# A change to a kernel

A Trainium2 kernel in raw Bass. Each change is traced through the code before it is run; then its result is given, and at the end why.

## The inputs

From the reference program:

~~~python
D_MODEL = 1024
BATCH = 1
SEQ = 512
DEPTH = 1
D_MIX = D_MODEL
D_GROUP = D_MIX // 4
HEAD_DIM = 64
N_HEADS = D_GROUP // HEAD_DIM
Q_BLOCK = 128
RWKV_LORA = 32
CONV_WIDTH = 4
LRU_C = 8.0
RMS_EPS = 1e-6
GN_EPS = 64e-5
N_RWKV_SHIFT = 3 * D_GROUP + 2 * RWKV_LORA
N_IN = 14 * D_GROUP + N_HEADS + 2 * RWKV_LORA
DEPTH_2 = 2
GRID_W = 64
CTX_LEN = 256
N_MIXERS = 4
GROUP_W = D_MODEL // N_MIXERS
MIX_W = N_MIXERS * GROUP_W
N_FOURIER = GROUP_W // HEAD_DIM
N_DIFF = GROUP_W // HEAD_DIM
DIFF_QK = HEAD_DIM // 2
DIFF_V = HEAD_DIM
N_NA = GROUP_W // HEAD_DIM
NA_KH_MAX = 8
NA_KW = 16
N_GMLP = GROUP_W // HEAD_DIM
CHUNK = 128
D_FF = 2816
CONV_W = 3
ROPE_BASE = 10000.0
EPS = 1e-6
IN_W = GROUP_W + 3 * GROUP_W + 3 * GROUP_W + 2 * GROUP_W
_drawn_inputs = setup_inputs
def setup_inputs(seed=0):
    out = dict(first_inputs(seed))
    for name, value in second_inputs(seed + 1).items():
        if name != "x":
            out[name + "_2"] = value
    return out
def setup_inputs(seed=0):
    import zlib
    import numpy as np
    out = dict(_drawn_inputs(seed))
    spreads = {}
    factors = {'rwkv_w2': 8.0,
     'rwkv_a0': 4.527,
     'rwkv_a2': 4.866,
     'rwkv_k_k': 4.205,
     'rwkv_k_a': 3.335,
     'rwkv_ln_g': 4.309,
     'rwkv_ln_b': 8.0,
     'lru_b_a': 8.0,
     'lru_b_x': 8.0,
     'g_mix_2': 8.0,
     'g_ffn_2': 6.663,
     'diff_qn_2': 8.0,
     'diff_kn_2': 8.0,
     'diff_lam_2': 8.0,
     'diff_subln_2': 64.0,
     'na_qn_2': 8.0,
     'na_kn_2': 8.0,
     'na_rpb_2': 64.0,
     'gmlp_norm_2': 8.0,
     'gmlp_b_2': 8.0,
     'ffn_conv_b_2': 7.089}
    for name, (base, spread) in spreads.items():
        noise = np.random.default_rng([zlib.crc32(name.encode()), seed]).standard_normal(out[name].shape)
        drawn = base * np.exp(spread * noise) if base else spread * noise
        out[name] = jnp.asarray(drawn.astype(out[name].dtype))
    for name, factor in factors.items():
        out[name] = (out[name] * factor).astype(out[name].dtype)
    return out
~~~

## The kernel

This version passes the check below. Parts that the changes do not touch are left out, as marked.

~~~python
from contextlib import ExitStack
import numpy as np
import concourse.bass as bass
from concourse import mybir
F32 = mybir.dt.float32
F32R = mybir.dt.float32r
ALU = mybir.AluOpType
ACT = mybir.ActivationFunctionType
AX = mybir.AxisListType.X
ds = bass.ds
P = 128
D = 1024
KD = D // P
S = 512
C = 256
NT = S // P
CT = C // P
# ... lines 18 to 21 left out
R = 32
# ... lines 23 to 110 left out
        self.sem = ctx.enter_context(nc.semaphore(name))
        self.n = 0
        self.base = 0
    def up(self, instruction, by=1):
# ... lines 115 to 127 left out
    def _(e):
        e.drain().then_inc(K.met.sem, 1)
        e.wait_ge(K.met.sem, goal)
    @K.block.vector
    def _(e):
        e.drain().then_inc(K.met.sem, 1)
        e.wait_ge(K.met.sem, goal)
    @K.block.scalar
    def _(e):
        e.drain().then_inc(K.met.sem, 1)
        e.wait_ge(K.met.sem, goal)
    @K.block.gpsimd
    def _(e):
        e.drain().then_inc(K.met.sem, 1)
        e.wait_ge(K.met.sem, goal)
    K.met.n = goal
    start_phase(K)
def arena(K, ctx, name, shape, dtype=F32):
# ... lines 146 to 155 left out
    for _ in range(n):
        pe.matmul(bank[:, :], const(K, "ones"), K.cst[:, 0:S], start=True, stop=True)
def const(K, name, rows=slice(0, P)):
# ... lines 159 to 163 left out
def rounded(K, name, n=0):
    at = (("ident", "causal_add", "head_row").index(name) + n) * P
    return K.cst_round[:, at:at + P]
def prm(K, name, col=0, n=1, rows=slice(0, P)):
    a = PRM[name][0] + col
    return K.prm[rows, a:a + n]
def row(K, name, first=0, n=G):
    a = ROW[name][0] + first
    return K.rows_first[:, a:a + n] if a < ROWS_FIRST else K.rows[:, a - ROWS_FIRST:a - ROWS_FIRST + n]
def stream_weights(K, n_units):
    @K.block.sync
    def _(sp):
        for j in range(RING):
            if j == 1:
                for n in range(4):
                    sp.wait_ge(K.x_slice[n].sem, 16)
                sp.wait_ge(K.signals["loaded"].sem, 32)
            sp.dma_start(K.ring[:, j], K.w_units[j]).then_inc(K.slot_full[j].sem, 16)
        with sp.Fori(0, n_units // RING - 1) as i:
            for j in range(RING):
                sp.wait_ge(K.unit_used.sem, i * RING + j + 1)
                sp.dma_start(K.ring[:, j], K.w_units[ds(i * RING + (j + RING), 1)]
                             .rearrange("u p n -> (u p) n")).then_inc(K.slot_full[j].sem, 16)
        for u in range(n_units - n_units % RING, n_units):
            sp.wait_ge(K.unit_used.sem, u - RING + 1)
            sp.dma_start(K.ring[:, u % RING], K.w_units[u]).then_inc(K.slot_full[u % RING].sem, 16)
# ... lines 190 to 253 left out
            if k >= 2:
                dve.wait_ge(high_ready.sem, high_ready.base + k - 1)
                low_ready.up(dve.tensor_tensor(dst[1][:, k - 2, :], t[:, k - 2, :], dst[0][:, k - 2, :].bitcast(F32),
                                               ALU.subtract))
            if k == 3:
                split_low(K, dve, 0, 3)
    return sums
def finish_norm(K, src, dst, parts, t, rstd, extra=None, warm=0, free=None):
    stat, rstd_ready, scaled, high_ready, low_ready = (K.signals[n] for n in (
        "stat", "rstd", "normed", "high_ready", "low_ready"))
    banks = (K.ps[0], K.ps[6])
    @K.block.tensor
    def _(pe):
        if free is not None:
            pe.wait_ge(*free)
        keep_warm(K, pe, K.ps[5], warm)
        for n, (c0, w, _, _, total, ready, last_two, _) in enumerate(parts):
            pe.wait_ge(K.signals["added"].sem, ready)
            pe.matmul(banks[n][:, 0:w], const(K, "ones"), total, start=True, stop=False)
            for i, (squares, squared) in enumerate(last_two):
                pe.wait_ge(K.signals["square"].sem, squared)
                mm = pe.matmul(banks[n][:, 0:w], const(K, "ones"), squares, start=False, stop=(i == 1))
            stat.up(mm)
        if extra is not None:
            pe.wait_ge(K.signals["added"].sem, extra[1])
            stat.up(pe.matmul(K.ps[7][:, :], const(K, "ones"), extra[0], start=True, stop=True))
        keep_warm(K, pe, K.ps[5], 3 - len(parts) - (extra is not None))
    @K.block.scalar
    def _(act):
        split_high(K, act, 0, 1)
        for n, (c0, w, _, shift, _, _, _, eps) in enumerate(parts):
            act.wait_ge(stat.sem, stat.base + n + 1)
            link(act, K.act_step, act.activation(rstd[:, c0:c0 + w], banks[n][:, 0:w], ACT.Ln, bias=eps[:, 0:1],
                                                 scale=1.0 / D))
            rstd_ready.up(act.activation(rstd[:, c0:c0 + w], rstd[:, c0:c0 + w], ACT.Exp, scale=-0.5))
            for k in range(KD):
                act.wait_ge(scaled.sem, scaled.base + n * KD + k + 1)
                high_ready.up(act.activation(dst[0][:, k, c0:c0 + w], t[:, k, c0:c0 + w], ACT.Identity, bias=shift(k)))
        if extra is not None:
            act.wait_ge(stat.sem, stat.base + len(parts) + 1)
            link(act, K.act_step, act.activation(extra[2], K.ps[7][:, :], ACT.Ln, bias=K.eps[:, 0:1], scale=1.0 / D))
            K.signals["extra_rstd"].up(act.activation(extra[2], extra[2], ACT.Exp, scale=-0.5))
    @K.block.vector
    def _(dve):
        split_low(K, dve, 0, 1)
        for n, (c0, w, gain, shift, _, _, _, _) in enumerate(parts):
            dve.wait_ge(rstd_ready.sem, rstd_ready.base + n + 1)
            for k in range(KD):
                scaled.up(dve.scalar_tensor_tensor(t[:, k, c0:c0 + w], src[:, k, c0:c0 + w], gain(k),
                                                   rstd[:, c0:c0 + w], ALU.mult, ALU.mult))
            for k in range(KD):
                dve.wait_ge(high_ready.sem, high_ready.base + n * KD + k + 1)
                high = dst[0][:, k, c0:c0 + w].bitcast(F32)
                low_ready.up(dve.scalar_tensor_tensor(dst[1][:, k, c0:c0 + w], t[:, k, c0:c0 + w],
                                                      shift(k), high, ALU.add, ALU.subtract))
def split_moving(K, src, dst, w, units=range(KD)):
    high_ready, low_ready = K.signals["high_ready"], K.signals["low_ready"]
    @K.block.scalar
    def _(act):
        for k in range(KD):
            high_ready.up(act.copy(dst[0][:, k, 0:w], src[:, units[k], 0:w]))
    @K.block.vector
    def _(dve):
        for k in range(KD):
            dve.wait_ge(high_ready.sem, high_ready.base + k + 1)
            low_ready.up(dve.tensor_tensor(dst[1][:, k, 0:w], src[:, units[k], 0:w], dst[0][:, k, 0:w].bitcast(F32),
                                           ALU.subtract))
def split_high(K, act, i, j, guard=True):
    q = K.unit + j
    act.wait_ge(K.slot_full[q % RING].sem, i * 16 + 16 * (q // RING + 1))
    if guard:
        act.wait_ge(K.unit_done.sem, i * RING + (K.unit_done.base + j - 1))
    act.copy(K.w_high[:, q % 2], K.ring[:, q % RING]).then_inc(K.high_split.sem, 1)
def split_low(K, dve, i, j):
    q = K.unit + j
    dve.wait_ge(K.high_split.sem, i * RING + (K.high_split.n + j))
    dve.tensor_tensor(K.w_low[:, q % 2], K.ring[:, q % RING], K.w_high[:, q % 2].bitcast(F32),
                      ALU.subtract).then_inc(K.unit_used.sem, 1)
def split_first(K):
    @K.block.scalar
# ... lines 334 to 339 stand in the diff
    K.unit_used.n += 1
def used_units(K, count, more):
    K.unit_used.n += count - 1 + more
    K.high_split.n += count - 1 + more
    K.unit_done.n += count
    K.unit += count
def weights(K, q, k):
    c = slice(k * P, k * P + P)
    return K.w_high[:, q % 2, c], K.w_low[:, q % 2, c]
def in_turns(eng, count, body, last_apart=False):
    turns, rest = divmod(count, RING)
    if last_apart:
        turns, rest = turns - 1, RING
    if turns:
        for j in range(RING):
            body(0, j)
    if turns == 2:
        for j in range(RING):
            body(1, j)
    elif turns > 2:
        with eng.Fori(1, turns) as i:
            for j in range(RING):
                body(i, j)
    for j in range(rest):
        body(turns, j)
def unit_part(K, pe, q, j, moving, s, pace=None, order=range(KD), between=None):
    bank, a, b = ((j, 0, S), (4 + j, S, S + C))[s]
    for n, k in enumerate(order):
        if n == 1 and between is not None:
            between(pe)
        if pace is not None:
            pe.wait_ge(K.signals["low_ready"].sem, pace + n + 1)
        mm = three_products(pe, K.ps[bank][:, 0:b - a], weights(K, q, k), tuple(m[:, k, a:b] for m in moving),
                            n == 0, n == KD - 1)
    return mm
def opening_part(K, pe, q, j, moving, s, part, pace=None):
    bank, a, b = ((j, 0, S), (4 + j, S, S + C))[s]
    ready = K.signals[("high_ready", "low_ready")[part]]
    for k in range(KD):
        if pace is not None:
            pe.wait_ge(ready.sem, pace[part] + k + 1)
        high, low = weights(K, q, k)
        mm = pe.matmul(K.ps[bank][:, 0:b - a], high, moving[part][:, k, a:b], start=(k == 0 and part == 0),
                       stop=(k == KD - 1 and part == 1), skip_group_check=True)
        if part == 0:
            mm = pe.matmul(K.ps[bank][:, 0:b - a], low, moving[part][:, k, a:b], start=False, stop=False,
                           skip_group_check=True)
    return mm
def open_latents(K, pe, q, moving, pace):
    pe.wait_ge(K.unit_used.sem, q + 1)
    opening_part(K, pe, q, 0, moving, 0, 0, pace)
    pe.wait_ge(K.unit_used.sem, q + 2)
    opening_part(K, pe, q + 1, 1, moving, 0, 0)
    return opening_part(K, pe, q, 0, moving, 0, 1, pace)
def open_context(K, pe, q, moving, pace):
    opening_part(K, pe, q, 0, moving, 1, 0, pace)
    return opening_part(K, pe, q, 0, moving, 1, 1, pace)
def project(K, count, with_ctx, evac_main, evac_ctx, moving, waits=None, paired=False, gather=None, beside=None,
            ctx_units=KD, order=range(KD), between=None):
    main_free, ctx_free, lat_done = (K.signals[n] for n in ("main_free", "ctx_free", "lat_done"))
    square, gathered, added = (K.signals[n] for n in ("square", "gathered", "added"))
    first = K.unit
    early_lat = gather is not None and with_ctx
    closed = sum(not entry[5] for entry in gather or ())
    @K.block.tensor
    def _(pe):
        def unit(i, j):
            q, opening = first + j, isinstance(i, int) and i == 0
            if paired and opening and j == 0:
                open_latents(K, pe, q, moving, waits[0])
                opening_part(K, pe, q + 1, 1, moving, 0, 1)
                open_context(K, pe, q, moving, waits[1]).then_inc(K.unit_done.sem, 1)
                return
            if paired and opening and j == 1:
                unit_part(K, pe, q, 1, moving, 1).then_inc(K.unit_done.sem, 1)
                return
            pe.wait_ge(K.unit_used.sem, i * RING + (q + 1))
            if not opening:
                pe.wait_ge(main_free.sem, i * RING + (j + main_free.base + 1 - RING))
                if with_ctx:
                    pe.wait_ge(ctx_free.sem, i * RING + (j + ctx_free.base + 1 - RING))
            paces = waits if waits and opening and j == 0 else (None, None)
            mm = unit_part(K, pe, q, j, moving, 0, paces[0], order, between if opening and j == 0 else None)
            if early_lat:
                lat_done.up(mm)
            if with_ctx and j < ctx_units:
                mm = unit_part(K, pe, q, j, moving, 1, paces[1], order)
            mm.then_inc(K.unit_done.sem, 1)
        in_turns(pe, count, unit)
# ... lines 429 to 464 left out
    def _(act):
        def take_squares(n):
            if n == KD - 1:
                act.wait_ge(added.sem, added.base + closed)
            elif n >= 3:
                act.wait_ge(gathered.sem, gathered.base + n - 2)
            for total, squares, src, scale, freed, _ in gather:
                if freed is not None:
                    act.wait_ge(freed.sem, freed.base + n + 1)
                square.up(act.activation(total if n == 0 else squares[:, n % 2, :], src(n), ACT.Square, scale=scale(n)))
        def unit(i, j):
            opening = isinstance(i, int) and i == 0
            if not (paired and opening and j == 0):
                split_high(K, act, i, j + 1)
            if gather is not None:
                take_squares(i * RING + j)
            elif with_ctx and j < ctx_units:
                act.wait_ge(K.unit_done.sem, i * RING + (j + K.unit_done.base + 1))
                evac_ctx(act, i * RING + j, K.ps[4 + j]).then_inc(ctx_free.sem, 1)
        in_turns(act, count, unit)
# ... lines 485 to 489 left out
def softmax_attention(K, items, neg_lam=None, beside=None, dve_beside=None, act_beside=None,
                      end=True, slots=2, follows=None, first=(None, None, None)):
# ... lines 492 to 646 left out
    def _(pe):
        for u in range(2):
            for n, m in enumerate(tiles):
                mm = pe.transpose(K.ps[u][:, n * P:n * P + P], y[:, m, u * P:u * P + P], const(K, "ident"))
            turned_up.up(mm)
    @K.block.vector
    def _(dve):
        for u in range(2):
            dve.wait_ge(turned_up.sem, turned_up.base + u + 1)
            put_done.up(put(dve, u, K.ps[u][:, 0:len(tiles) * P]))
# ... lines 657 to 683 left out
    softmax_attention(K, items, None, pe_beside, dve_beside, normal_act, end=False)
# ... lines 685 to 770 left out
def stick_breaking_attention(K, rooms, p, v, out, parts, put_forgetting):
# ... lines 772 to 895 left out
        split_high(K, act, 0, 0, guard=False)
        act.wait_ge(put.sem, put.base + H)
        high(TILE_ORDER[7])
    K.high_split.n += 1
# ... lines 900 to 959 left out
def recur_and_project(K, pairs, p, v, h, scratch, small, early, sums, token_rstd):
# ... lines 961 to 1016 left out
    def first_high(act, n):
        q = UNIT_AT[n]
        act.wait_ge(K.slot_full[q % RING].sem, 16 * (q // RING + 1))
        act.wait_ge(K.unit_done.sem, K.unit_done.base + n - 1)
        act.copy(K.w_high[:, n % 2], K.ring[:, q % RING]).then_inc(K.high_split.sem, 1)
    def first_low(dve, n):
        q = UNIT_AT[n]
        dve.wait_ge(K.high_split.sem, n + 1)
        dve.wait_ge(K.unit_used.sem, q)
        dve.tensor_tensor(K.w_low[:, n % 2], K.ring[:, q % RING], K.w_high[:, n % 2].bitcast(F32),
# ... lines 1027 to 1030 left out
    def _(pool):
        sig["padded"].up(pool.memset(p[:, :, 0:PAD], 0.0))
        K.loaded_late.up(pool.dma_start(lora, K.lora_dram), 16)
        pool.wait_ge(norm_low.sem, normed_x)
        K.loaded_late.up(pool.dma_start(lru_w, K.lru_w_dram.rearrange("p (a b) -> p a b", a=4)), 16)
    @K.block.tensor
    def _(pe):
        filler = [N_STEADY, 0]
        K.pairs_modulated, K.mods_summed, K.mods_copied = 0, sig["mods_summed"], sig["mods_copied"]
# ... lines 1040 to 1062 left out
        for j in range(N1T):
            pe.wait_ge(K.unit_used.sem, j + 1)
            for m in range(NT):
                for kk_ in range(2):
# ... lines 1067 to 1069 left out
                    mm = three_products(pe, K.ps[m][:, :], tuple(x[:, kt % EARLY, m * P:m * P + P] for x in early),
                                        (K.w_high[:, j % 2, c], K.w_low[:, j % 2, c]), kt == 0, kt == KD - 1)
# ... lines 1072 to 1243 left out
    def _(pool):
        for g in range(NT // 2):
            for lev in range(1, STEPS):
                for b in range(2):
                    n = g * STEPS + lev - 1
                    pool.wait_ge(taken.sem, taken.base + 2 * g + b + 1)
                    if n:
                        pool.wait_ge(m_up[b].sem, m_up[b].base + n)
                    mask = const(K, "level")[:, lev * HD:lev * HD + HD]
                    x_ready[b].up(pool.tensor_tensor(x_mat[b].rearrange("p e i t -> p (e i) t"),
                                                     a_mat[b][:, 0].rearrange("p e i t -> p (e i) t"), four(mask),
                                                     ALU.mult))
# ... lines 1256 to 1585 left out
    K.unit = K.unit_used.n = FIRST_ENTRIES
    K.high_split.n = N1T + len(ORDER)
# ... lines 1588 to 1590 left out
def modulation_pairs(K, pe, n):
    for _ in range(min(n, MOD_PAIRS - K.pairs_modulated)):
# ... lines 1593 to 1597 left out
        which = int(g >= MOD_PASS[0])
# ... lines 1599 to 1602 left out
        for u in range(2):
            pe.wait_ge(K.slot_full[(q + u) % RING].sem, 16 * ((q + u) // RING + 1))
            for kk in range(2):
                c = 2 * u + kk
                mm = pe.matmul(K.ps[7][MOD_ROWS * c:MOD_ROWS * c + MOD_ROWS, :],
                               K.cond[:, 4 * half + c, at:at + MOD_ROWS],
                               K.ring[:, (q + u) % RING, kk * S:kk * S + S], start=(row_group == half == 0),
# ... lines 1610 to 1648 left out
def modulated_norm(K, layer, which, with_ctx, h, t, rstd, sums, gain=None, eps=None, extra=None, warm=0, free=None):
    shift = 3 * KD * which
    parts = []
    for s, (c0, w) in enumerate(((0, S), (S, C))[:1 + with_ctx]):
# ... lines 1653 to 1664 left out
def job_parts(first, with_ctx_q):
    return [(first + i, c0, w) for i in range(4) for c0, w in ((0, S), (S, C))[:1 + (i < 2 or with_ctx_q)]]
# ... lines 1667 to 1695 left out
def token_projections(K, layer, ctx_out, p, v, uv, moving, rope, swapped_sin, sq, rs):
# ... lines 1697 to 1707 left out
    def _(pe):
        step = 0
        for b, tiles in enumerate(counts):
            for j in range(4):
                q = first + 4 * b + j
                pe.wait_ge(K.unit_used.sem, q + 1)
                for m in range(tiles):
# ... lines 1715 to 1722 left out
                    for kk in range(2):
                        k, c = 2 * j + kk, slice(kk * S, kk * S + S)
                        mm = three_products(pe, K.ps[m][:, :], tuple(x[:, k, m * P:m * P + P] for x in moving),
                                            (K.w_high[:, q % 2, c], K.w_low[:, q % 2, c]), k == 0, k == KD - 1)
# ... lines 1727 to 1772 left out
    def _(act):
        step, tile_count = 0, 0
        for b, tiles in enumerate(counts):
            for j in range(4):
                split_high(K, act, 0, 4 * b + j + 1)
                for m in range(tiles):
                    n = (step - 1) // 2
                    if step % 2 and n < len(jobs):
                        root(act, n, K.act_step)
                    step += 1
            for m in range(0 if b else NT, tiles):
                if m == tiles - 1:
                    act.wait_ge(K.unit_done.sem, base + 4 * b + 4)
                else:
                    act.wait_ge(tile_done.sem, tile_done.base + tile_count + m + 1)
                if b:
                    uv_out.up(act.activation(uv[:, m, :], K.ps[m][:, :], ACT.Gelu_apprx_tanh))
                else:
                    ctx_tile_out.up(act.copy(v[:, m, :], K.ps[m][:, :]))
            tile_count += tiles - 1
# ... lines 1793 to 1797 left out
def differential_attention(K, layer, ctx_out, p, v, y, h_parts, sq, rs):
# ... lines 1799 to 1844 left out
    def pe_beside(pe, t):
# ... lines 1846 to 1851 left out
        a, b = ((0, S), (S, S + C))[s]
# ... lines 1853 to 1886 left out
    def act_beside(act, t):
        n = done_piece(t)
        if n is not None and pieces[n][1] == 1:
            wait_piece(act, n)
            bank_free.up(act.copy(p[:, NK + pieces[n][0], S:S + C], bank[:, 0:C]))
# ... lines 1892 to 1908 left out
def neighbourhood_attention(K, layer, ctx_out, p, v, uv, y, y2, z, odd, bias, dft, ws, squares, stats, y_parts):
    items = []
    for tiles in (range(NT), range(NT, MT))[:1 + ctx_out]:
        for pair in range(H // 2):
            for m in tiles:
                for hd in (2 * pair, 2 * pair + 1):
# ... lines 1915 to 1917 left out
                    keys.append((p[r, NK + pair, S:S + C], len(local) * P, C))
                    q = p[r, NQ + pair, m * P:m * P + P]
                    items.append(dict(
                        scores=[[[(q, *part)] for part in keys]], kw=len(local) * P + C, tiles=[*local, NT, NT + 1],
# ... lines 1922 to 1928 left out
    parts = [(0, NT, S)] + ([(NT, MT, C)] if ctx_out else [])
# ... lines 1930 to 2052 left out
    softmax_attention(K, items, None, pe_beside, dve_beside, act_beside, slots=4, follows=K.signals["normed"], end=False)
# ... lines 2054 to 2068 left out
    def _(dve):
        for u in range(2):
            dve.wait_ge(turned_up.sem, turned_up.base + u + 1)
            ins = dve.tensor_copy(p[:, NK + u, 0:S].rearrange("p (r b c) -> p r b c", b=NT, c=16),
                                  in_blocks(K.ps[1 + u][:, :]))
            if not ctx_out:
                turned_out.up(ins)
        if ctx_out:
            dve.wait_ge(turned_up.sem, turned_up.base + 3)
            for u in range(2):
                turned_out.up(dve.tensor_copy(p[:, NK + u, S:S + C], K.ps[3][:, u * C:u * C + C]))
        for n in (6, 7):
            dve.wait_ge(high_ready.sem, high_ready.base + n - 5)
            out_low(K, dve, p, y_parts, OUT_ORDER[n], n_tiles * P)
    @K.block.scalar
    def _(act):
        for n in (6, 7):
            act.wait_ge(turned_out.sem, turned_out.base + n - 5)
            out_high(K, act, p, y_parts, OUT_ORDER[n], n_tiles * P)
    return turn_output
def feed_forward(K, layer, with_ctx, sums, out):
    W = S + C if with_ctx else S
    conv, gate_done = K.signals["conv"], K.signals["silu"]
    spans = [(0, S)] + ([(S, C)] if with_ctx else [])
# ... lines 2093 to 2096 left out
    with ExitStack() as ctx:
        hid = arena(K, ctx, "hidden", [P, KF, S + C])
        inner = ctx.enter_context(ExitStack())
        h = arena_pair(K, inner, "h", [P, KD, S + C])
        t_late = arena(K, inner, "conv_out", [P, 2, S + C])
        with ExitStack() as early:
            t_early = arena(K, early, "conv_out", [P, 2, S + C])
        mv = (arena_pair(K, inner, "hidden_part", [P, 2, S + C]), tuple(x[:, 0:2, :] for x in h))
# ... lines 2105 to 2112 left out
        def _(pe):
            def unit(i, j):
                q, opening = first + j, isinstance(i, int) and i == 0
                if opening and j == 0:
                    mm = open_latents(K, pe, q, h, waits[0])
                    if with_ctx:
                        opening_part(K, pe, q + 1, 1, h, 0, 1)
                        mm = open_context(K, pe, q, h, waits[1])
                elif opening and j == 1:
                    mm = unit_part(K, pe, q, 1, h, 1) if with_ctx else opening_part(K, pe, q, 1, h, 0, 1)
                else:
                    pe.wait_ge(K.unit_used.sem, i * RING + (q + 1))
                    if not opening:
                        pe.wait_ge(conv.sem, i * RING + (j + conv.base + 1))
                    mm = unit_part(K, pe, q, j, h, 0)
                    if with_ctx:
                        mm = unit_part(K, pe, q, j, h, 1)
                mm.then_inc(K.unit_done.sem, 1)
            in_turns(pe, 2 * KF, unit, True)
        @K.block.scalar
        def _(act):
            def activate(i, j):
                if j % 2:
                    act.wait_ge(conv.sem, i * RING + (j + conv.base + RING))
                    act.activation(t(j - 1, 0, W), t(j - 1, 0, W), ACT.Silu).then_inc(gate_done.sem, 1)
            def unit(i, j):
                if not (isinstance(i, int) and i == j == 0):
                    split_high(K, act, i, j + 1)
                activate(i, j)
                if isinstance(i, int) and (i, j) == (TURNS - 1, 2):
                    act.wait_ge(K.conv_step.sem, products + 10 * i + 5)
                    act.copy(mv[0][0][:, :, 0:W], hidden(0)).then_inc(high_ready.sem, 1)
            in_turns(act, 2 * KF, unit, True)
            split_high(K, act, TURNS - 1, RING + 1)
            act.copy(mv[1][0][:, :, 0:W], hidden(1)).then_inc(high_ready.sem, 1)
# ... lines 2148 to 2209 left out
        def _(pe):
            def unit(i, j, n=None):
# ... lines 2212 to 2224 left out
                for kk, o, which in steps:
# ... lines 2226 to 2235 left out
                    if with_ctx and 1 in which:
                        if reuse and kk == 0:
                            pe.wait_ge(ctx_put.sem, ctx_put.base + o + 1)
                        mm = three_products(pe, K.ps[4 + o][:, 0:C], w, tuple(m[:, S:S + C] for m in x), start, stop)
# ... lines 2240 to 2250 left out
        def _(act):
# ... lines 2252 to 2257 left out
            def squares(n):
# ... lines 2259 to 2262 left out
                for c0, w, s, done in ((0, S, 0, put), (S, C, 1, ctx_put)):
# ... lines 2264 to 2285 left out
        def _(dve):
# ... lines 2287 to 2303 left out
            def take_ctx(a, o):
                n = 4 * a + o
                wait_out(a, o, ctx_out_done, 3)
                ctx_put.up(dve.scalar_tensor_tensor(K.xT[:, n, S:S + C], K.ps[4 + o][:, 0:C],
                                                    K.mods[:, layer, 5 * KD + n, 1:2], K.xT[:, n, S:S + C],
                                                    ALU.mult, ALU.add))
            def add(n, s):
                c0, w = ((0, S), (S, C))[s]
# ... lines 2312 to 2351 left out
        def _(sp):
            stored = K.signals["stored"]
            for a, b in ((0, 4), (4, 5), (5, 6), (6, 7), (7, 8)):
                sp.wait_ge(put.sem, put.base + b)
                stored.up(sp.dma_start(out[:, a:b], K.xT[:, a:b, 0:S]), 16)
            sp.wait_ge(stored.sem, stored.n)
SIGNALS = ("met", "act_step", "dve_step", "conv_step", "unit_used", "loaded_late", "unit_done", "high_split",
# ... lines 2359 to 2367 left out
def build(nc, dram):
    with ExitStack() as ctx:
        K = Kit()
        K.nc, K.serial, K.unit = nc, 0, 0
        K.signals = {n: Signal(nc, ctx, n) for n in SIGNALS}
        K.met, K.unit_used, K.loaded_late = (K.signals[n] for n in ("met", "unit_used", "loaded_late"))
        K.unit_done, K.high_split = K.signals["unit_done"], K.signals["high_split"]
        K.act_step, K.dve_step, K.conv_step = (K.signals[n] for n in ("act_step", "dve_step", "conv_step"))
        K.slot_full = [Signal(nc, ctx, f"slot_full{j}") for j in range(RING)]
        K.na_values = nc.dram_tensor("na_values", (S, G), F32).ap()
        K.w_units, K.lru_w_dram, K.lora_dram = dram["w_units"], dram["lru_w"], dram["lora"]
        sb = lambda name, shape: ctx.enter_context(nc.sbuf_tensor(name, shape, F32))
        K.psum = ctx.enter_context(nc.psum_tensor("psum", [P, 8 * S], F32))
        K.ps = [K.psum[:, j * S:(j + 1) * S] for j in range(8)]
        K.ring = sb("ring", [P, RING, KD * P])
        K.xT = sb("xT", [P, KD, S + C])
        K.w_high, K.w_low = arena_pair(K, ctx, "unit", [P, 2, KD * P])
        K.cst = sb("constants", [P, width(CONST)])
        K.prm = sb("parameters", [P, NPRM])
        K.rows = sb("row_parameters", [P, NROW - ROWS_FIRST])
        K.sums = sb("sums", [P, S + C])
        K.final = sb("final", [P, 2, KD])
        K.x_slice = [K.signals[f"x_slice{n}"] for n in range(4)]
        K.mods = sb("mods", [P, 2, 6 * KD, 2])
        K.gains = sb("gains", [P, 2, 2, 2, KD])
        scal = sb("scalars", [P, 8])
        K.eps, K.gn_eps, K.one, K.half, K.minus_half, K.eps_squared = (scal[:, j:j + 1] for j in range(6))
        K.neg_lam = scal[:, 6:8]
        first = ctx.enter_context(ExitStack())
        K.cst_first = arena(K, first, "constants_first", [P, width(CONST_FIRST)])
        K.rows_first = arena(K, first, "row_parameters_first", [P, ROWS_FIRST])
        K.cst_round = arena(K, first, "constants_rounded", [P, (2 + H) * P], F32R)
        K.fox_gate = arena(K, first, "forget_gate_parts", [P, S], F32R)
        K.cond = arena(K, first, "cond", [P, KD, 2 * MOD_ROWS - 2])
        K.mods_by_row = arena(K, first, "mods_by_row", [P, 2, S])
        K.block = ctx.enter_context(nc.Block())
        loaded, K.loaded_rest = K.signals["loaded"], K.signals["loaded_rest"]
        @K.block.scalar
        def _(act):
            gain = prm(K, "norm_g", 0, KD)
            K.signals["gain_loaded"].up(act.dma_start(gain, dram["parameters"][:, 0:KD]), 16)
            for n in range(4):
                K.x_slice[n].up(act.dma_start(K.xT[:, 2 * n:2 * n + 2, 0:S], dram["x"][:, 2 * n:2 * n + 2]), 16)
            for dst, src in ((K.cst[:, :], dram["constants"]), (K.prm[:, KD:], dram["parameters"][:, KD:])):
                loaded.up(act.dma_start(dst, src), 16)
        @K.block.gpsimd
        def _(pool):
            for at, value in ((K.eps, EPS), (K.gn_eps, GN_EPS), (K.one, 1.0), (K.half, HALF),
                              (K.minus_half, -HALF), (K.eps_squared, EPS * EPS)):
                pool.memset(at, value)
            pool.memset(K.cond[:, :, :], 0.0)
        stream_weights(K, N_UNITS)
        @K.block.tensor
        def _(pe):
            pe.sem_inc(K.unit_done.sem, 1)
        K.unit_done.n = 1
        meet(K)
        @K.block.gpsimd
        def _(pool):
            for n in range(4):
                pool.wait_ge(K.x_slice[n].sem, 16)
            pool.wait_ge(loaded.sem, loaded.n)
            for dst, src in ((K.cst_first[:, :], dram["constants_first"]),
                             (K.rows[:, :], dram["row_parameters"][:, ROWS_FIRST:]),
                             (K.rows_first[:, :], dram["row_parameters"][:, 0:ROWS_FIRST])):
                K.loaded_rest.up(pool.dma_start(dst, src), 16)
# ... lines 2434 to 2437 left out
def first_block(K, dram):
    with ExitStack() as ctx:
# ... lines 2440 to 2458 left out
        def _(pool):
            pool.wait_ge(K.signals["y_out"].sem, recurred)
            for dst, src in ((K.xT[:, :, 0:S], dram["x"]), (K.xT[:, :, S:S + C], dram["ctx"])):
                K.signals["x_again"].up(pool.dma_start(dst, src), 16)
# ... lines 2463 to 2472 left out
        def _(dve):
            dve.wait_ge(x_again.sem, x_again.n)
        @K.block.scalar
        def _(act):
            act.wait_ge(x_again.sem, x_again.n)
# ... lines 2478 to 2482 left out
        gather = [(K.sums[:, 0:S], lat_squares, lat, lambda n: K.final[:, 0, n:n + 1], main_free, False),
                  (plain[:, :], plain_squares, lat, one, main_free, True),
                  (K.sums[:, S:S + C], ctx_squares, lambda n: K.xT[:, n, S:S + C], one, None, False)]
        project(K, KD, False, add_to_x, None, parts, (pace,), gather=gather, order=TILE_ORDER,
                beside=lambda dve, n: finish_modulation(K, dve) if n == 0 else None)
    return ([(K.sums[:, 0:S], added.n - 2, last_squares(K, lambda n: lat_squares[:, n, :], 0, 3)),
             (K.sums[:, S:S + C], added.n - 1, last_squares(K, lambda n: ctx_squares[:, n, :], 2, 3))],
# ... lines 2490 to 2503 left out
def mixers(K, layer, ctx_out, dram, sums, plain):
    late, tables = K.loaded_late, K.signals["loaded_tables"]
    with ExitStack() as ctx:
        p = arena(K, ctx, "p", [P, N2F, S + C])
# ... lines 2508 to 2510 left out
        with ExitStack() as later:
            y_low = arena(K, later, "y_low", [P, KD, S + C], F32R)
# ... lines 2513 to 2515 left out
        h = arena_pair(K, inner, "h", [P, KD, S + C])
        with ExitStack() as rope_room:
# ... lines 2518 to 2527 left out
            def _(pool):
                pool.wait_ge(stat.sem, stat.n)
                tables.up(pool.dma_start(rope[:, :, :], dram["rope"]), 16)
# ... lines 2531 to 2536 left out
            def feature(first):
                return (lambda dve, u, bank: dve.tensor_copy(at_unit(p, u + first, 0, S), bank[:, :]),
                        lambda act, u, bank: act.copy(at_unit(p, u + first, S, S + C), bank[:, 0:C]))
# ... lines 2540 to 2544 left out
        def _(pool):
            tile_out = K.signals["tile_out"]
            pool.wait_ge(tile_out.sem, tile_out.n)
            for e in range(2):
                for tile in range(NT):
                    for at, c0, n in ((0, 8 + 16 * tile, 16),) if tile < 3 else ((0, 0, 8), (8, 56, 8)):
                        to = K.na_values.rearrange("(t m e c) f -> c t e m f", t=NT, m=NT, e=2)[at:at + n, tile, e]
                        moved.up(pool.dma_start(to, v[e * HD + c0:e * HD + c0 + n, 0:NT, G:2 * G]), 16)
            pool.wait_ge(moved.sem, moved.n)
            moved.up(pool.dma_start(values, K.na_values.rearrange("(t p) f -> p t f", p=P)), 16)
# ... lines 2555 to 2566 left out
        h = arena(K, inner, "y_high", [P, KD, S + C], F32R), y_low
        @K.block.gpsimd
        def _(pool):
            pool.wait_ge(K.unit_done.sem, all_projected)
            late.up(pool.dma_start(dft[:, :, :], dram["dft"]), 16)
            for table, src in ((ws[:, :, :], dram["gmlp_ws"][:, layer]),
                               (bias[:, :, :, :], dram["na_bias"][:, layer])):
                tables.up(pool.dma_start(table, src), 16)
        start_phase(K)
        @K.block.vector
        def _(dve):
            dve.wait_ge(tables.sem, tables.n)
# ... lines 2579 to 2584 left out
        def cnt(dve, u, bank):
            x = at_unit(K.xT, u, S, S + C)
            return dve.scalar_tensor_tensor(x, bank[:, 0:C], K.mods[:, layer, u + 2 * KD, 1:2], x, ALU.mult, ALU.add)
        main_free, ctx_free, added = (K.signals[n] for n in ("main_free", "ctx_free", "added"))
        squares = v[:, :, :].rearrange("p m f -> p (m f)")[:, 0:2 * (S + C)].rearrange("p (n c) -> p n c", n=2)
        one = lambda n: 1.0
        gather = [(K.sums[:, 0:S], squares[:, :, 0:S], lambda n: K.xT[:, n, 0:S], one, main_free, False),
                  (K.sums[:, S:S + C], squares[:, :, S:S + C], lambda n: K.xT[:, n, S:S + C], one, ctx_free, False)][:1 + ctx_out]
        project(K, KD, ctx_out, lat, cnt, h, (pace, None), gather=gather, order=OUT_ORDER,
                between=turn_output)
    return [(K.sums[:, c0:c0 + w], added.n - ctx_out + s,
             last_squares(K, lambda n, c0=c0, w=w: squares[:, n, c0:c0 + w], s, 1 + ctx_out))
            for s, (c0, w) in enumerate(((0, S), (S, C))[:1 + ctx_out])]
def width(table):
    return max(b for _, b in table.values())
# ... lines 2600 to 2658 left out
    blocks.update(rr=cols(w1, rw, g), rk=cols(w1, rw + g, g), rv=cols(w1, rw + 2 * g, g))
# ... lines 2660 to 2711 left out
    for kind, block in enumerate((0, 1, 3)):
# ... lines 2713 to 2738 left out
~~~

## The check

Each version is built for the chip and then run in the instruction-level simulator with its race detector on. The run must end, and the outputs must be finite and agree with the reference within bounds. A version can fail by a data race, a semaphore race, a deadlock, NaN or inf, wrong values, a read of memory that it has not written, or a refusal by the build. The simulator fills memory that was never written with NaN and refuses most reads of bytes that still belong to an earlier tile.

## Change 1, to the kernel above

~~~diff
--- before.py
+++ after.py
@@ -334,6 +334,11 @@
     def _(act):
         split_high(K, act, 0, 0, guard=False)
     K.high_split.n += 1
+    @K.block.tensor
+    def _(pe):
+        pe.wait_ge(K.high_split.sem, 1)
+        for _ in range(7):
+            pe.matmul(K.ps[7][:, :], K.w_high[:, 0, 0:P], K.w_high[:, 0, 0:S], start=True, stop=True)
     @K.block.vector
     def _(dve):
         split_low(K, dve, 0, 0)
~~~

### Trace

1. The diff has one hunk, in `split_first`. It adds a PE block between `K.high_split.n += 1` and the vector block: a wait on `high_split` for the absolute value 1, then seven matmuls. Both operands come from `K.w_high` slot 0, columns 0:128 stationary and 0:512 moving. The output is bank `K.ps[7]`, all 512 columns, `start=True, stop=True`. There is no increment and no allocation.

2. Operands. `K.w_high, K.w_low = arena_pair(K, ctx, "unit", [P, 2, KD * P])` gives 1024 columns per slot, so 0:128 and 0:512 are in bounds. `token_projections` passes `K.w_high[:, q % 2, c]` with 512 columns as moving, and `weights` passes 128-column slices as stationary; both uses are fp32r on PE. Here both operands share one dtype. The output is 512 fp32, or 2048 bytes, exactly one bank, as the Trainium skill's PSUM page permits. Legal.

3. Who writes slot 0 before the read? `split_high(K, act, 0, 0, guard=False)` has q = `K.unit` + 0. With `K.unit` = 0 as `build` sets it, `slot_full[0]` is awaited for 16, then `act.copy(K.w_high[:, 0], K.ring[:, 0]).then_inc(K.high_split.sem, 1)` runs. The increment sits on the copy, so value 1 means that all 1024 columns have landed. No unwritten bytes are read on that first call.

4. Would a second call break this? On a later call the absolute 1 would already be met, and PE could read while ACT writes. The call sites are left out, so the counts must speak. `project` runs `split_high(K, act, i, j + 1)` for j up to the last, so a phase of 8 units also splits the next phase's unit 0. `token_projections` does the same with `4 * b + j + 1`. ACT's `unit` in `feed_forward` skips only its i = j = 0 trip, because `finish_norm` has `split_high(K, act, 0, 1)`. `used_units` accordingly adds `count - 1 + more`. The output projection of the first block gets its opening split from the separate `split_high(K, act, 0, 0, guard=False)` in the stick-breaking part, with its own `K.high_split.n += 1`. The only phase left without an opening split is the very first. `guard=False`, with no `unit_done` wait, fits a start where nothing has yet read slot 0. The printed lines point to one call with `K.unit` = 0.

5. Who overwrites slot 0 next? `first_norm` splits q = 1, which is slot 1. `split_high(K, act, 0, 2)` writes slot 0 after `unit_done` reaches `unit_done.base + 1`. The first increment is PE's `sem_inc` in `build`; the following ones come from unit matmuls, queued after the seven. The Trainium skill's tensor-engine page says that MATMULs start and complete in program order, so that completion covers the fillers' reads. DVE's `split_low` only reads `w_high` and writes `w_low`, which the new lines do not touch. Closed by the `unit_done` wait.

6. Is bank 7 in use? The printed users are the `extra` sum in `finish_norm` (`pe.matmul(K.ps[7][:, :], ... start=True, stop=True)`), whose ACT reader waits on `stat`, and `modulation_pairs`. Both writers are PE and come later in its stream than an opening split. The ACT reader is ordered after a `stat` increment on a matmul behind the fillers. No earlier reader of bank 7 is printed before the first norm. No two engines meet in the bank.

7. Could the fillers' leftover `has_written` bits add onto a sum? The `extra` matmul uses `start=True` over the whole bank. `modulation_pairs` begins with `start=(row_group == half == 0...`; the remainder of that expression is left out, but the bank already held an earlier PE sum there if `extra` ran, and its first matmuls carry the start flag per `MOD_ROWS` group. Filler data is finite weight products and is never read. Closed as far as printed.

8. Deadlock? PE now waits for ACT's copy, which waits for ring slot 0. The sync stream issues j = 0 with no wait; its `x_slice` and `loaded` waits begin at j == 1. ACT's split waits on nothing from PE. The new block's PE successors only start later. DVE's `split_low` waits only on `high_split`. No cycle.

9. Semaphore race? `high_split` has only ACT increments, one queue, and the wait consumes and clears nothing. Value 1 can come only from the first copy.

10. The riskiest access is the PE read of `K.w_high[:, 0]`. It is closed in front by `pe.wait_ge(K.high_split.sem, 1)` on the opening call, and behind by the `unit_done` wait in `split_high`. The remaining doubt is the unseen call count. The fillers warm the array and leave no value that anything uses; the forecast is a pass.

Verdict before the run: it passes the check (chance of passing: 87 in 100).

### Result

The version passed the check. It also gave the right result on a Trainium2 chip.

## Why change 1 passed

A near version failed with a data race:

~~~text
RaceCondition: Single-core race (core 0)
WRITE(ring) without proper synchronization with prior op READ(ring) which is PE instruction #2, but this WRITE is only synchronized with PE instructions through #0. The current op is SDMA packets on HWDGE queue of SP (qSPDynamicHW) engines 0,1,2,3,4,5,6,7,8,9,10,11,12,13,14,15 (#4 on engine 0).
Prior Instruction I-165 :  PE Matmult out=[dt.float32@psum_set+3584:[[4096, 128], [1, 512]]] in=[dt.float32@ring_set:[[4096, 128], [1, 512]], dt.float32@ring_set:[[4096, 128], [1, 128]]] start_tensor_calc=True stop_tensor_calc=True tile_size=(128, 128) tile_position=(0, 0) 
[cut]
~~~

From that version to this one:

~~~diff
--- before.py
+++ after.py
@@ -337,7 +337,7 @@
     @K.block.tensor
     def _(pe):
-        pe.wait_ge(K.slot_full[0].sem, 16)
-        for n in (S, S, C):
-            pe.matmul(K.ps[7][:, 0:n], K.ring[:, 0, 0:P], K.ring[:, 0, 0:n], start=True, stop=True)
+        pe.wait_ge(K.high_split.sem, 1)
+        for _ in range(7):
+            pe.matmul(K.ps[7][:, :], K.w_high[:, 0, 0:P], K.w_high[:, 0, 0:S], start=True, stop=True)
     @K.block.vector
     def _(dve):
~~~

The easiest place to break is reuse of the memory that the fillers read, since nothing is incremented on their behalf. The near version read `K.ring[:, 0]`. That slot is refilled by SP in `stream_weights` after `sp.wait_ge(K.unit_used.sem, i * RING + j + 1)`, and the `unit_used` increment sits on the DVE subtraction in `split_low`. That subtraction waits for ACT's copy, so it covers ACT and DVE, not PE. The message says this: the SP write of `ring` is synchronized with PE only through #0, while PE #2 is an unordered read. Its output at 3584, or 7 × 512, and 512 columns make it one of the two `S`-wide fillers.

The passing version reads `K.w_high[:, 0]` instead. `pe.wait_ge(K.high_split.sem, 1)` puts the read behind ACT's copy. The next writer of that slot, `split_high(K, act, 0, 2)`, waits for `K.unit_done.base + j - 1`, here `K.unit_done.base + 1`. Beyond the early `sem_inc`, `unit_done` rises on PE unit matmuls queued after the fillers, and the Trainium skill's TensorE page says MATMULs complete in program order. The deciding rule is from the code and the message: a buffer's next writer must be ordered after every reader, here through its release semaphore. The setting of `unit_done.base` and the call `split_high(K, act, 0, 2)` are left out. The chip run agreed with the right result.

The trace in hindsight. Step 5 decided it: the slot's next writer waits on PE's own `unit_done`. Step 6 is false in "The printed users are the `extra` sum in `finish_norm`" and `modulation_pairs`: `take_ctx` reads `K.ps[4 + o]` with `n = 4 * a + o`, so o = 3 is bank 7 as well. The PE matmuls whose sums those reads take also come later in PE's stream, and the reads wait for them, so the finding stands.

Step 7 is false in "the remainder of that expression is left out": the argument `start=(row_group == half == 0)` is printed whole, and what is left out is how `row_group` and `half` are set. Step 4 inferred a single opening call from counts because the call sites are left out. The simulator's pass settles for this program that no race arises from the literal wait of 1 and that no deadlock occurs; the correct outputs show that the filler sums in bank 7 do no harm.

To carry over. When warm-up matmuls are pointed at a live buffer, find that buffer's next writer and check that its release semaphore covers PE's reads, not only those of the engines that read it before.
